# A change to a kernel

A Trainium2 kernel in raw Bass. Each change is traced through the code before it is run; then its result is given, and at the end why.

## The inputs

From the reference program:

~~~python
D_MODEL = 1024
BATCH = 1
SEQ = 256
DEPTH = 2
DEC_BATCH = 8
DEC_SEQ = 1
PAST_LEN = 256
PAGE_SIZE = 128
N_HEADS = 4
HEAD_DIM = 64
V_DIM = 2 * HEAD_DIM
QK_W = N_HEADS * 2 * HEAD_DIM
ATTN_W = N_HEADS * V_DIM
POOL_WINDOWS = (2, 4, 8, 16)
N_POOL_GROUPS = len(POOL_WINDOWS)
POOL_W = D_MODEL // 2
POOL_GROUP_W = POOL_W // N_POOL_GROUPS
POOL_BUF = max(POOL_WINDOWS) - 1
N_BRANCH = 2
IN_COLS = 2 * QK_W + ATTN_W + POOL_W + N_BRANCH * D_MODEL
N_BUCKETS = 32
MAX_DISTANCE = 128
D_FF = 2816
N_EXPERTS = 8
TOP_K = 2
D_EXPERT = 3584
N_DENSE = (DEPTH + 1) // 2
N_MOE = DEPTH // 2
Q_BLOCK = 128
EPS = 1e-6
kernel_name = "hybrid_diffattn_pool_gated_decoder_step"
F32 = jnp.float32
_drawn_inputs = setup_inputs
def setup_inputs(seed: int = 0) -> dict:
    key = jax.random.key(seed)
    ks = iter(jax.random.split(key, 40))
    def nrm(shape, scale):
        return jax.random.normal(next(ks), shape, F32) * scale
    n_pages = PAST_LEN // PAGE_SIZE
    n_used = DEC_BATCH * n_pages
    n_phys = n_used + max(1, n_used // 4)
    perm = jax.random.permutation(next(ks), n_phys)
    page_table = perm[:n_used].reshape(DEC_BATCH, n_pages).astype(jnp.int32)
    D = D_MODEL
    return {
        "x_prompt": nrm((BATCH, SEQ, D), 1.0),
        "x_sample": nrm((DEC_BATCH, DEC_SEQ, D), 1.0),
        "c_prompt": nrm((BATCH, D), 1.0),
        "c_sample": nrm((DEC_BATCH, D), 1.0),
        "cache_k": nrm((DEPTH, n_phys, PAGE_SIZE, N_HEADS, 2, HEAD_DIM), 1.0),
        "cache_v": nrm((DEPTH, n_phys, PAGE_SIZE, N_HEADS, V_DIM), 1.0),
        "state_pool": nrm((DEPTH, DEC_BATCH, POOL_BUF, POOL_W), 1.0),
        "page_table": page_table,
        "rel_bias": nrm((N_BUCKETS, N_HEADS), 0.5),
        "w_ada": nrm((DEPTH, D, 6 * D), 0.5 * D ** -0.5),
        "b_ada": nrm((DEPTH, 6 * D), 0.02),
        "g_mix": 1.0 + nrm((DEPTH, D), 0.02),
        "g_ffn": 1.0 + nrm((DEPTH, D), 0.02),
        "w_in": nrm((DEPTH, D, IN_COLS), D ** -0.5),
        "q_norm": 1.0 + nrm((DEPTH, 2, HEAD_DIM), 0.02),
        "k_norm": 1.0 + nrm((DEPTH, 2, HEAD_DIM), 0.02),
        "diff_lambda": nrm((DEPTH, 4, HEAD_DIM), 0.1),
        "subln": 1.0 + nrm((DEPTH, V_DIM), 0.02),
        "w_pool": nrm((DEPTH, N_POOL_GROUPS, POOL_GROUP_W, POOL_GROUP_W), POOL_GROUP_W ** -0.5),
        "pool_scale": 1.0 + nrm((DEPTH, POOL_W), 0.1),
        "w_branch": nrm((DEPTH, ATTN_W + POOL_W, D), (ATTN_W) ** -0.5),
        "w_out": nrm((DEPTH, D, D), D ** -0.5),
        "w_ff_gate": nrm((N_DENSE, D, D_FF), D ** -0.5),
        "w_ff_up": nrm((N_DENSE, D, D_FF), D ** -0.5),
        "w_ff_down": nrm((N_DENSE, D_FF, D), D_FF ** -0.5),
        "w_router": nrm((N_MOE, D, N_EXPERTS), D ** -0.5),
        "w_exp_gate": nrm((N_MOE, N_EXPERTS, D, D_EXPERT), D ** -0.5),
        "w_exp_up": nrm((N_MOE, N_EXPERTS, D, D_EXPERT), D ** -0.5),
        "w_exp_down": nrm((N_MOE, N_EXPERTS, D_EXPERT, D), D_EXPERT ** -0.5),
    }
def setup_inputs(seed=0):
    import zlib
    import numpy as np
    out = dict(_drawn_inputs(seed))
    spreads = {}
    factors = {'g_mix': 2.958,
     'g_ffn': 4.344,
     'q_norm': 7.171,
     'k_norm': 3.015,
     'diff_lambda': 2.977,
     'subln': 6.955}
    for name, (base, spread) in spreads.items():
        noise = np.random.default_rng([zlib.crc32(name.encode()), seed]).standard_normal(out[name].shape)
        drawn = base * np.exp(spread * noise) if base else spread * noise
        out[name] = __import__('jax').numpy.asarray(drawn.astype(out[name].dtype))
    for name, factor in factors.items():
        out[name] = (out[name] * factor).astype(out[name].dtype)
    return out
~~~

## The kernel

This version passes the check below. Parts that the changes do not touch are left out, as marked.

~~~python
from collections import namedtuple
from contextlib import ExitStack
import numpy as np
import concourse.bass as bass
from concourse import mybir
F32 = mybir.dt.float32
I32 = mybir.dt.int32
ALU = mybir.AluOpType
ACT = mybir.ActivationFunctionType
AX = mybir.AxisListType
P = 128
LAYERS = 2
D = 1024
DC = D // P
S = 256
NS = 8
T = S + NS
NC = 1 + NS
# ... lines 19 to 33 left out
E = 8
CAP = 96
BODY = 7
BODIES = FE // P // BODY
WIDE = BODY * P
SLICE = WIDE // 4
TILES = CAP // 32
TURNS = E * BODIES
# ... lines 42 to 61 left out
    half = BUCKETS // 2
# ... lines 63 to 65 left out
def constants():
    c = np.zeros((P, CW), np.float32)
    def put(name, a):
# ... lines 69 to 88 left out
    put("slot", np.tile(np.arange(CAP), (P, 1)))
    put("slot_col", np.arange(P).reshape(P, 1) % 32 + 32 * np.arange(TILES).reshape(1, TILES))
    put("first", np.tile(np.arange(8, 0, -1), (P, 1)))
# ... lines 92 to 94 left out
    put("fold", np.tile(np.eye(32)[:, 0:E], (4, 1)))
# ... lines 96 to 99 left out
    put("inv", np.tile(i.reshape(1, 64), (P, 1)))
# ... lines 101 to 103 left out
        self.engine, self.sem, self.n = engine, sem, 0
# ... lines 105 to 108 left out
def build(nc, A, O, const_in):
    ctx = ExitStack()
    with ctx:
# ... lines 112 to 115 left out
        bank = [ctx.enter_context(nc.psum_tensor(f"bank{i}", [P, 512], F32)) for i in range(8)]
# ... lines 117 to 121 left out
        mod = sb("mod", [P, 48, NC])
# ... lines 123 to 135 left out
        zeros = sb("zeros", [P, 256])
# ... lines 137 to 144 left out
        def layout(parts, at=0):
# ... lines 146 to 157 left out
        def const(name, rows=P):
            return cst[0:rows, CO[name][0]:CO[name][1]]
        ident, ones, halves, before = const("ident"), const("ones"), const("halves"), const("before")
        inv_count = const("inv").rearrange("p (g t) -> p g t", g=H)
        PRO = layout([("x_tok", [P, 2, D]), ("xs_tok", [NS, D]), ("c_tok", [NC, D]), ("c_act", [NC, D]),
# ... lines 163 to 165 left out
        ATT = layout([("q_raw", [P, H, T]), ("qz", [P, 2, H, S]), ("q_s", [P, H, NS]), ("kT", [P, H, T]),
                      ("vT", [P, H, T]), ("u_ext", [P, H, BUF + S]), ("u_s", [P, H, NS]), ("u_last", [P, H, 23]),
                      ("yT", [P, H, T]), ("gate", [P, GC, T]), ("v_tok", [P, 2, 512]), ("k_tok", [P, 2, 512]),
# ... lines 169 to 173 left out
        oT = ATT["q_raw"]
        q_wide = [ATT["gate"].rearrange("p a b -> p (a b)")[:, 8 * T:8 * T + 2048].rearrange("p (b n) -> p b n", b=4),
                  sq[:, :, :].rearrange("p a b -> p (a b)")[:, 0:2048].rearrange("p (b n) -> p b n", b=4)]
        o_sq = ATT["prob"].rearrange("p a b -> p (a b)")[:, 0:2 * T].rearrange("p (a b) -> p a b", a=2)
        scr_a = sq[:, :, :].rearrange("p a b -> p (a b)")[:, 0:4 * 271].rearrange("p (g t) -> p g t", g=4)
# ... lines 179 to 189 stand in the diff
        x_tok_s = flat["silu"][0:NS, 0:D]
        gate_tok = flat["act"][:, 0:D]
        gate_tok_s = flat["h_tok"][0:NS, 2 * D:3 * D]
        picked = [[v[:, i * D:(i + 1) * D] for i in range(2)] + [flat["h_tok"][0:NS, j * D:(j + 1) * D]]
                  for j, v in enumerate((hT_flat, sq_flat))]
# ... lines 195 to 200 stand in the diff
        def slot(s):
            if s < RING:
                return ring[:, s, :, :]
            return extra[:, s - RING, :].rearrange("p (c n) -> p c n", c=DC)
        def wide(s):
# ... lines 206 to 212 left out
        def pair_cols(s):
            return ring[:, s:s + 2, :, :].rearrange("p s c n -> p (s c n)").rearrange("p (c n) -> p c n", c=DC)
        def pair(s):
            return ring[:, s:s + 2, :, :].rearrange("p s c n -> p s (c n)")
        h_rows = nc.dram_tensor("h_rows", [E * T, D], F32, kind="Internal").ap()
# ... lines 218 to 224 stand in the diff
                 exp_out a_ready a_mm aT_out av_mm o_out raw_s_mm raw_s_out top_s_ready exp_s_out prob_s_ready a_s_mm
                 a_s_out o_s_out o_square o_sum_mm o_root o_ready d_ready pool_mm y_ready branch_out x_new silu_out
                 act_out y_mm y_added route_mm logits_out sel_ready rank_mm routed h_got_mm h_got_out put_y_mm
                 final_mm final_out stored dve_step kv_used v_turned eps_set h_scaled pb_mm pb_out w_pool_in pooled
                 exp_two v_out_u got_ready gu_used d_used gu_mm silu_e act_e turned y_out put_ready routing_mm
                 wide_out turn_mm turn_out all_up_mm all_act_raw all_y_mm all_added all_cmb_mm all_cmb h_put
                 h_in_ready y_stored y_kept y_got scaled gate_mm gate_tok_out out_stored""".split()
# ... lines 232 to 304 left out
        def experts(dve, step, f, act_t, silu, add_f, read_mod):
# ... lines 306 to 309 left out
            dve.tensor_copy(F["wt_wide"], bank[6][:, 0:T]).then_inc(s.logits_kept, 1)
# ... lines 311 to 328 left out
            dve.tensor_tensor(F["sel"][:, 0:3, :], F["sel"][:, 0:3, :], valid.to_broadcast([P, 3, E]), ALU.mult).then_inc(s.sel_ready, 1)
# ... lines 330 to 369 left out
            dve.tensor_tensor(F["wt"], F["wt"], key, ALU.add).then_inc(s.wt_ready, 1)
            base = Step(dve, s.scaled)
# ... lines 372 to 378 left out
                    dve.scalar_tensor_tensor(out=F["put"][:, t, :], in0=bank[5][:, 0:T],
                                             scalar=const("slot_col")[:, t:t + 1], in1=F["wt_wide"],
                                             op0=ALU.is_equal, op1=ALU.mult).then_inc(s.put_ready, 1)
            def add_picked(i):
                rows = min(P, T - i * P)
                x = x_tok[:, i, :] if i < 2 else x_tok_s
                gate = gate_tok if i < 2 else gate_tok_s
                for j in range(2):
                    base(dve.scalar_tensor_tensor(out=picked[j][i], in0=picked[j][i], scalar=m[0:rows, i, j:j + 1], in1=gate,
                                                  op0=ALU.mult, op1=ALU.mult))
                    base(dve.tensor_tensor(x, x, picked[j][i], ALU.add))
            most = dve.value_load(most_i[0:1, 0:1], min_val=0, max_val=T)
            with dve.If(most < CAP + 1):
                for m_ in range(TURNS):
                    e, b = m_ // BODIES, m_ % BODIES
                    for t in range(TILES):
                        dve.wait_ge(s.silu_e, TILES * m_ + t + 1)
                        if m_:
                            dve.wait_ge(s.turned, TILES * (m_ - 1) + t + 1)
                        dve.tensor_tensor(F["act_tok"][:, t, :].rearrange("p (i n) -> p n i", i=BODY),
                                          bank[t][:, SLICE:2 * SLICE].rearrange("p (n i) -> p n i", i=BODY),
                                          F["silu_tok"][:, t, :].rearrange("p (n i) -> p n i", i=BODY),
                                          ALU.mult).then_inc(s.act_e, 1)
                    if m_ >= 2:
                        dve.wait_ge(s.d_used, BODY * (m_ - 1))
                    for t in range(TILES):
                        dve.wait_ge(s.act_e, TILES * m_ + t + 1)
                        dve.transpose(F["actT"][:, m_ % 2, t, :], F["act_tok"][:, t, :]).then_inc(s.turned, 1)
# ... lines 407 to 409 left out
                            dve.tensor_copy(dst, src[0:E, 0:T]).then_inc(s.turn_out, 1)
                    if b == 2 and e < E - 1:
                        read_rows(e + 1)
                    if e == E - 1:
                        if b == 1:
# ... lines 415 to 431 stand in the diff
                    base(dve.tensor_tensor(y_out[0:NS, 2, n], bank[(6, 7, 3, 4)[q]][0:NS, 0:S], gate_tok_s[:, n], ALU.mult))
                    dve.tensor_tensor(y_out[0:NS, 2, n], y_out[0:NS, 2, n], x_tok_s[:, n], ALU.add).then_inc(s.final_out, 1)
            with dve.Else():
                dve.wait_ge(s.tok_out, 6)
                dve.wait_ge(s.h_put, 16 * 6)
                step(dve.memset(f, 0.0))
                for dst, src in ((F["rankT"], bank[7]), (F["wtT"], bank[5])):
                    dve.wait_ge(s.turn_mm, 1)
                    dve.tensor_copy(dst, src[0:E, 0:T]).then_inc(s.turn_out, 1)
                for e in range(E):
# ... lines 442 to 444 left out
                with dve.Fori(0, E) as e:
                    with dve.Fori(0, BODIES) as b:
                        n = e * BODIES + b
                        for c in range(BODY):
                            dve.wait_ge(s.silu_e, n * BODY + (c + 1))
                            if c < BODY - 1:
                                dve.wait_ge(s.all_up_mm, n * (BODY - 1) + (c + 1))
# ... lines 452 to 454 left out
                            dve.wait_ge(s.all_act_raw, n * BODY + (c + 1))
                            dve.tensor_tensor(act_t[:, c, :], act_t[:, c, :], all_cmb[:, bass.ds(e, 1), :].rearrange("p e n -> p (e n)"),
                                              ALU.mult).then_inc(s.act_e, 1)
                        for j in range(DC):
                            if j < DC - 1:
                                dve.wait_ge(s.all_y_mm, n * (DC - 1) + (j + 1))
                            else:
                                dve.wait_ge(s.d_used, n * BODY + BODY)
# ... lines 463 to 467 left out
                for i in range(3):
                    rows = min(P, T - i * P)
                    for half in range(2):
# ... lines 471 to 474 left out
                        elif i == 1:
                            r.then_inc(s.final_out, 2)
                        else:
                            r.then_inc(s.final_out, 2)
        @block.sync
        def _(sp):
            cached = []
            for n, (key, src) in enumerate(stream):
                if key[0] in PAIRED:
                    if key[2] % 2 == 0:
                        if n >= RING:
                            sp.wait_ge(s.pages_used, freed(n + 1 - RING))
                        sp.dma_start(pair_cols(n % RING), src).then_inc(page_in[n % RING], 16)
                    continue
                if n >= RING:
                    sp.wait_ge(s.pages_used, freed(n - RING))
                if key[0] != "v":
                    sp.dma_start(slot(n % RING), src).then_inc(page_in[n % RING], 16)
                    continue
                if not cached:
                    sp.wait_ge(s.inputs_in, INPUTS)
                    cached = [sp.value_load(table[0:1, i:i + 1], min_val=0, max_val=PHYS - 1) for i in range(NS * PAGES)]
                for j in range(PAGES):
                    sp.dma_start(wide(n % RING)[:, 512 * j:512 * j + 512],
                                 A["cache_v"][key[1]][bass.ds(cached[PAGES * key[2] + j], 1)].rearrange(
                                     "o p h e -> (o p) (h e)")).then_inc(page_in[n % RING], 16)
            def gate_up_pages(m):
                e, b = m // BODIES, m % BODIES
                for r in range(DC):
                    for half, w in ((0, A["w_exp_gate"]), (1, A["w_exp_up"])):
                        at = eslot[2 * r + half]
                        if m:
                            sp.wait_ge(s.gu_used, DC * (m - 1) + r + 1)
                        else:
                            sp.wait_ge(s.pages_used, STRAIGHT - RING + 2 * r + 2)
                        sp.dma_start(wide(at)[:, 0:WIDE],
                                     w[0, e, r * P:(r + 1) * P, b * WIDE:(b + 1) * WIDE]).then_inc(page_in[at], 16)
            def down_pages(m):
                e, b = m // BODIES, m % BODIES
                rows = A["w_exp_down"][0, e, b * WIDE:(b + 1) * WIDE, :].rearrange("(p i) d -> p (i d)", i=BODY)
                for i in range(0, BODY, 2):
                    n = min(2, BODY - i)
                    at = eslot[2 * DC + i]
                    if m:
                        sp.wait_ge(s.d_used, BODY * (m - 1) + i + n)
                    elif at < RING:
                        sp.wait_ge(s.pages_used, STRAIGHT - RING + 2 * DC + i + n)
                    else:
                        sp.wait_ge(s.x_new, 3 * DC)
                        sp.wait_ge(s.pooled, LAYERS)
                    sp.dma_start(run(at, n), rows[:, i * D:(i + n) * D]).then_inc(page_in[at], 16)
            for m in range(TURNS):
                gate_up_pages(m)
                if m:
                    down_pages(m - 1)
            down_pages(TURNS - 1)
            for half in range(2):
                n = slice(512 * half, 512 * half + 512)
                sp.wait_ge(s.final_out, 2 * half + 2)
                sp.dma_start(O[0][0].rearrange("(i p) d -> p i d", p=P)[:, :, n], y_out[:, 0:2, n]).then_inc(s.out_stored, 16)
            sp.wait_ge(s.final_out, 8)
            sp.dma_start(O[1].rearrange("b t d -> (b t) d"), y_out[0:NS, 2, :]).then_inc(s.out_stored, 16)
            sp.wait_ge(s.out_stored, 16 * 3)
        @block.gpsimd
        def _(pool):
            rows = PRO["vec_a"], PRO["vec_b"]
            for dst, src in (
                    (rows[0][0:96, :], A["b_ada"].rearrange("l (j p) -> (l j) p", p=P)),
# ... lines 543 to 548 left out
                pool.dma_start(dst, src).then_inc(s.vectors_in, 16)
            for dst, src in (
# ... lines 551 to 554 left out
                pool.dma_start(dst, src).then_inc(s.inputs_in, 16)
            pool.wait_ge(s.eps_set, 3)
            pool.dma_start(w_route[:, :, 0:E], A["w_router"][0].rearrange("(c p) e -> p c e", p=P)).then_inc(s.inputs_in, 16)
            pool.wait_ge(s.inputs_in, INPUTS)
            page = [pool.value_load(table[0:1, i:i + 1], min_val=0, max_val=PHYS - 1) for i in range(NS * PAGES)]
            stores = 0
            for l in range(LAYERS):
                for b in range(NS):
                    pool.dma_start(O[7][l, b:b + 1, 0:BUF - 1, :], A["state_pool"][l, b:b + 1, 1:BUF, :]).then_inc(s.stored, 16)
# ... lines 564 to 570 left out
            for l in range(LAYERS):
# ... lines 572 to 583 left out
                for i in range(NS * PAGES):
                    if i == KV_RING:
                        pool.wait_ge(s.ks_ready, l + 1)
                        pool.dma_start(q_rows[NS * l:NS * l + NS, :], ATT["qs_tok"]).then_inc(s.q_kept, 16)
                        pool.wait_ge(s.q_kept, 16 * (l + 1))
                        pool.dma_start(q_wide[0], q_rows[NS * l:NS * l + 4, :].partition_broadcast(P)).then_inc(s.q_low_in, 16)
                        pool.wait_ge(s.d_ready, l + 1)
                        pool.dma_start(q_wide[1], q_rows[NS * l + 4:NS * l + NS, :].partition_broadcast(P)).then_inc(s.q_high_in, 16)
# ... lines 592 to 608 left out
                if l == 0:
                    pool.wait_ge(s.eps_set, 3)
                    for e in range(E):
                        for rows in h_rows[e * T:e * T + CAP, :], y_rows[e * CAP:(e + 1) * CAP, :]:
                            pool.dma_start(rows.rearrange("r (a n) -> r a n", a=4),
                                           zeros[0:CAP, :].unsqueeze(1).broadcast_to([CAP, 4, 256])).then_inc(s.stored, 16)
                            stores += 1
            pool.wait_ge(s.routed, 2)
            pool.wait_ge(s.tok_out, 12)
            for i in range(3):
                rows = min(P, T - i * P)
                for j in range(2):
                    pool.indirect_dma_start(h_rows, bass.IndirectOffsetOnAxis(ap=row_of[0:rows, j, i:i + 1], axis=0),
                                            FFN["h_tok"][0:rows, i, :], None).then_inc(s.h_put, 16)
# ... lines 623 to 631 left out
        def _(act):
            act.dma_start(PRO["c_tok"][0:1, :], A["c_prompt"]).then_inc(s.c_in, 16)
            act.dma_start(PRO["c_tok"][1:NC, :], A["c_sample"]).then_inc(s.c_in, 16)
            act.dma_start(cst[:, 0:2 * P], const_in[:, 0:2 * P]).then_inc(s.c_in, 16)
            act.dma_start(PRO["x_tok"], A["x_prompt"][0].rearrange("(i p) d -> p i d", p=P)).then_inc(s.tokens_in, 16)
            act.dma_start(PRO["xs_tok"], A["x_sample"].rearrange("b t d -> (b t) d")).then_inc(s.tokens_in, 16)
            act.dma_start(cst[:, 2 * P:WHOLE], const_in[:, 2 * P:WHOLE]).then_inc(s.rest_in, 16)
            act.dma_start(cst[0:NS, WHOLE:CW], const_in[0:NS, WHOLE:CW]).then_inc(s.rest_in, 16)
            act.wait_ge(s.c_in, 16 * 3)
# ... lines 641 to 645 left out
            def norm(n):
# ... lines 647 to 659 left out
                if n == 2 * LAYERS - 1:
                    act.wait_ge(s.pooled, LAYERS)
                    for i in range(3):
                        rows = min(P, T - i * P)
                        x = x_tok[:, i, :] if i < 2 else x_tok_s
                        for half in range(2):
                            act.wait_ge(s.tok_mm, 2 * i + half + 1)
                            act.copy(x[:, 512 * half:512 * half + 512], bank[2 * i + half][0:rows, :]).then_inc(s.tok_out, 1)
# ... lines 668 to 671 left out
            for l in range(LAYERS):
# ... lines 673 to 706 left out
                def read_k(i):
# ... lines 708 to 710 left out
                    act.copy(ATT["k_tok"][:, i, :], bank[7 - i][:, :]).then_inc(s.k_out, 1)
                def read_a(h):
# ... lines 713 to 715 left out
                    act.copy(ATT["aT"][:, h % 2, :], bank[h % 2][:, 0:384]).then_inc(s.aT_out, 1)
# ... lines 717 to 720 left out
                for g in range(GC):
# ... lines 722 to 727 left out
                    act.wait_ge(s.pages_used, used_up("z", l, 16 + g))
                    if g == 8:
                        act.wait_ge(s.raw_ready, NS * l + 4)
                    act.activation(ATT["gate"][:, g, :], bank[2 + g % 2][:, 0:T], ACT.Tanh, scale=0.5).then_inc(s.gate_out, 1)
# ... lines 732 to 759 left out
                if l == 0:
                    touch(ACT.Silu)
                    k = 0
                    for n in FF_GROUPS:
                        for c in range(n):
                            act.wait_ge(s.pages_used, used_up("gate", 0, k))
                            if c == 0:
                                act.wait_ge(s.act_out, k) if k else act.wait_ge(s.pooled, 1)
                            act.activation(FFN["silu"][:, c, :], bank[c % 2][:, 0:T], ACT.Silu).then_inc(s.silu_out, 1)
                            k += 1
                else:
                    touch(ACT.Exp)
                    for half in range(2):
                        act.wait_ge(s.tok_mm, 6 + half + 1)
                        for i in range(3):
                            rows = min(P, T - i * P)
                            act.copy(FFN["h_tok"][0:rows, i, :].rearrange("p (g r n) -> p r g n", g=4, r=DC)[:, 4 * half:4 * half + 4, :, :],
                                     bank[2 * i + half][0:rows, :].rearrange("p (r g n) -> p r g n", r=4, g=4)).then_inc(s.tok_out, 1)
                    act.wait_ge(s.logits_out, 1)
                    act.activation(FFN["max"][:, :, 3:4], FFN["max"][:, :, 3:4], ACT.Exp).then_inc(s.exp_two, 1)
                    touch(ACT.Silu)
                    act.wait_ge(s.routed, 1)
                    def read_y(e):
                        act.wait_ge(s.d_used, BODY * BODIES * (e + 1))
                        if e:
                            act.wait_ge(s.y_stored, 64 * e)
                        act.copy(FFN["y"][:, 0:2, :], bank[3][:, :].rearrange("p (t n) -> p t n", t=2)).then_inc(s.y_out, 1)
                        act.copy(FFN["y"][:, 2, :], bank[4][:, 0:S]).then_inc(s.y_out, 1)
                    def store_y(e):
                        act.wait_ge(s.y_out, 2 * (e + 1))
                        for q in range(4):
                            act.dma_start(y_rows[e * CAP:(e + 1) * CAP, q * S:(q + 1) * S].rearrange("(t r) n -> r t n", t=TILES),
                                          FFN["y"][32 * q:32 * q + 32, :, :]).then_inc(s.y_stored, 16)
                    def load_h(e):
                        if e == 1:
                            act.wait_ge(s.h_put, 16 * 6)
                        else:
                            act.wait_ge(s.h_got_out, TILES * e)
                        for g in range(4):
                            act.dma_start(h_in[32 * g:32 * g + 32, :, :],
                                          h_rows[e * T:e * T + CAP, g * S:(g + 1) * S].rearrange("(t r) n -> r t n", t=TILES)
                                          ).then_inc(s.h_in_ready, 16)
                    most = act.value_load(most_i[0:1, 0:1], min_val=0, max_val=T)
                    with act.If(most < CAP + 1):
                        for m in range(TURNS):
                            e, b = m // BODIES, m % BODIES
                            for t in range(TILES):
                                if t < TILES - 1:
                                    act.wait_ge(s.gu_mm, (TILES - 1) * m + t + 1)
                                else:
                                    act.wait_ge(s.gu_used, DC * (m + 1))
                                act.activation(FFN["silu_tok"][:, t, :], bank[t][:, 0:SLICE], ACT.Silu).then_inc(s.silu_e, 1)
                            if b == 0 and e:
                                read_y(e - 1)
                                store_y(e - 1)
                            if b == 1 and e < E - 1:
                                load_h(e + 1)
                            if m == 1:
# ... lines 818 to 833 stand in the diff
                                act.wait_ge(s.gu_mm, n * BODY + (c + 1))
                                act.activation(FFN["silu"][:, c, :], bank[c % 2][:, 0:T], ACT.Silu).then_inc(s.silu_e, 1)
        @block.tensor
        def _(pe):
            used = [0]
# ... lines 839 to 847 left out
            def column(out, w, x, ready=None):
# ... lines 849 to 852 left out
                mm.then_inc(s.pages_used, 1)
            def modulation(l, n, b):
# ... lines 855 to 860 left out
                mm.then_inc(s.pages_used, 1)
            pe.wait_ge(s.c_in, 16 * 3)
# ... lines 863 to 869 left out
            pe.wait_ge(s.tokens_in, 16 * 2)
            for c in range(DC):
# ... lines 872 to 875 left out
                pe.transpose(bank[2 + c % 4][:, S:T], PRO["xs_tok"][:, c * P:(c + 1) * P], ident[0:NS, 0:NS]).then_inc(s.x_mm, 1)
            for n in range(4, 8):
                modulation(0, n, 0)
            pe.wait_ge(s.vectors_in, VECTORS)
            pe.transpose(bank[6][:, 0:112], PRO["vec_a"], ident[0:112, 0:112])
            pe.transpose(bank[6][:, 112:142], PRO["vec_b"], ident[0:30, 0:30]).then_inc(s.vec_mm, 1)
            def sums(n):
                if n % 2:
                    pe.wait_ge(s.sq_added, n // 2 + 1)
# ... lines 885 to 893 left out
            for n in range(8, 16):
                modulation(0, n, 0)
                if n in (13, 14):
                    if n == 13:
                        pe.wait_ge(s.inputs_in, INPUTS)
# ... lines 899 to 904 left out
            pe.wait_ge(s.rest_in, 16 * 2)
# ... lines 906 to 915 left out
            for l in range(LAYERS):
# ... lines 917 to 922 left out
                def z(i):
# ... lines 924 to 940 left out
                    mm.then_inc(s.pages_used, 1)
# ... lines 942 to 971 left out
                def values(b):
# ... lines 973 to 985 left out
                    mm.then_inc(s.pages_used, 1)
# ... lines 987 to 1080 left out
                for j in range(8):
# ... lines 1082 to 1086 left out
                    mm.then_inc(s.pages_used, 1)
                out_bank = (0, 1, 6)
                for j in range(8):
# ... lines 1090 to 1096 left out
                    mm.then_inc(s.pages_used, 1)
# ... lines 1098 to 1106 left out
                def full_down(n, k, adds):
                    downs = [page("down", l, k + c) for c in range(n)]
                    for j in range(DC):
                        if j >= 3 or adds:
                            pe.wait_ge(s.y_added, adds + max(j - 2, 0))
                        for c in range(n):
# ... lines 1113 to 1116 left out
                            if j == DC - 1:
                                mm.then_inc(s.pages_used, 1)
# ... lines 1119 to 1127 left out
            for i in range(3):
                rows = min(P, T - i * P)
                for half in range(2):
# ... lines 1131 to 1133 left out
                    t.then_inc(s.tok_mm, 1)
            def turn_h(c):
# ... lines 1136 to 1138 left out
                if c % 4 == 3:
                    tr.then_inc(s.tok_mm, 1)
# ... lines 1141 to 1147 left out
            pe.wait_ge(s.tok_out, 6)
# ... lines 1149 to 1155 left out
            pe.wait_ge(s.logits_kept, 1)
# ... lines 1157 to 1166 left out
            pe.matmul(bank[6][:, 320:320 + 4 * E], before, FFN["sel"][:, :, :].rearrange("p i e -> p (i e)"), start=True, stop=False,
                      skip_group_check=True)
            for j in range(3):
                mm = pe.matmul(bank[6][:, 320 + (j + 1) * E:320 + 4 * E].rearrange("p (i e) -> p i e", e=E), ones,
                               FFN["sel"][:, j, :].unsqueeze(1).broadcast_to([P, 3 - j, E]), start=False, stop=(j == 2),
# ... lines 1172 to 1175 left out
            def turn_routing():
                for src, dst in ((FFN["rank"], bank[7]), (FFN["wt"], bank[5])):
                    for i in range(3):
                        rows = min(P, T - i * P)
                        t = pe.transpose(dst[0:E, i * P:i * P + rows], src[0:rows, i, :], ident[0:rows, 0:rows])
# ... lines 1181 to 1183 left out
            def gather():
                pe.wait_ge(s.got_ready, 3)
                pe.wait_ge(s.tok_out, 12)
                for t in range(TILES):
                    for i in range(3):
                        rows = min(P, T - i * P)
                        for g in range(4):
                            mm = pe.matmul(bank[3 + t][32 * g:32 * g + 32, 0:S],
                                           FFN["got"][0:rows, i, 32 * t:32 * t + 32],
                                           FFN["h_tok"][0:rows, i, g * S:(g + 1) * S],
# ... lines 1194 to 1205 stand in the diff
                    if samples:
                        mm = pe.transpose(bank[5 + c // 4][0:NS, (c % 4) * P:(c % 4 + 1) * P], mod[:, 40 + c, 1:NC], ident)
                    else:
                        mm = pe.matmul(bank[5 + c // 4][:, (c % 4) * P:(c % 4 + 1) * P],
# ... lines 1210 to 1215 stand in the diff
                for r in range(DC):
                    at = eslot[2 * r]
                    pe.wait_ge(page_in[at], landed[at] + 16 * (m + 1))
                    pe.wait_ge(page_in[at + 1], landed[at + 1] + 16 * (m + 1))
                    w = pair(at)[:, :, 0:WIDE]
                    for t in range(TILES):
                        if r == 0 and m:
                            pe.wait_ge(s.act_e, TILES * (m - 1) + t + 1)
                        if r == 0 and m % BODIES == 0:
                            pe.wait_ge(s.h_got_out, TILES * e + t + 1)
                        for g in range(4):
                            mm = pe.matmul(bank[t][32 * g:32 * g + 32, 0:2 * SLICE].rearrange("p (s n) -> p s n", s=2),
                                           tokens[:, t, 32 * r:32 * r + 32], w[:, :, SLICE * g:SLICE * (g + 1)],
                                           start=(r == 0), stop=(r == DC - 1), skip_group_check=True)
                        if r == DC - 1 and t < TILES - 1:
                            mm.then_inc(s.gu_mm, 1)
                    mm.then_inc(s.gu_used, 1)
            def down_turn(m):
                e = m // BODIES
                if m % BODIES == 0:
                    if e:
                        pe.wait_ge(s.y_out, 2 * e)
                pe.wait_ge(s.turned, TILES * (m + 1))
                for i in range(BODY):
# ... lines 1240 to 1242 left out
                    for t in range(TILES):
                        for q in range(4):
                            mm = pe.matmul(bank[3 + t // 2][32 * q:32 * q + 32, (t % 2) * S:(t % 2 + 1) * S],
                                           FFN["actT"][:, m % 2, t, 32 * i:32 * i + 32], wide(at)[:, q * S:(q + 1) * S],
                                           start=(m % BODIES == 0 and i == 0 and t != 1), stop=(m % BODIES == BODIES - 1 and i == BODY - 1),
                                           skip_group_check=True)
# ... lines 1249 to 1263 stand in the diff
            pe.wait_ge(s.routed, 1)
            most = pe.value_load(most_i[0:1, 0:1], min_val=0, max_val=T)
            with pe.If(most < CAP + 1):
                for m in range(TURNS + 1):
                    if m < TURNS:
                        gate_up_turn(m)
                    if m == 0:
                        pe.wait_ge(s.wt_ready, 1)
# ... lines 1272 to 1279 left out
            with pe.Else():
                pe.wait_ge(s.h_got_out, TILES)
                pe.wait_ge(s.wt_ready, 1)
                turn_routing()
                pe.wait_ge(s.turn_out, 2)
                for e in range(E):
                    if e:
                        pe.wait_ge(s.all_cmb, e)
                    pe.matmul(bank[7][:, 0:T], chosen(e), FFN["wtT"], start=True, stop=True).then_inc(s.all_cmb_mm, 1)
                with pe.Fori(0, E) as e:
                    with pe.Fori(0, BODIES) as b:
                        n = e * BODIES + b
                        for c in range(BODY):
                            if c >= 2:
                                pe.wait_ge(s.act_e, n * BODY + (c - 1))
# ... lines 1295 to 1308 left out
                        pe.wait_ge(s.act_e, n * BODY + BODY)
                        for j in range(DC):
                            if j >= 4:
                                pe.wait_ge(s.all_added, n * DC + (j - 3))
                            for i in range(BODY):
# ... lines 1314 to 1318 left out
                                if j == DC - 1:
                                    mm.then_inc(s.d_used, 1)
# ... lines 1321 to 1332 left out
        def _(dve):
# ... lines 1334 to 1339 left out
            dve.memset(zeros[:, :], 0.0).then_inc(s.eps_set, 1)
# ... lines 1341 to 1356 left out
            dve.wait_ge(s.inputs_in, INPUTS)
            step(dve.tensor_copy(PRO["rb_rows"].rearrange("p (b h m) -> p b h m", b=NS, h=H),
                                 PRO["rb"].unsqueeze(1).unsqueeze(3).broadcast_to([BUCKETS + 1, NS, H, 2])))
            dve.tensor_copy(PRO["rb_wide"], PRO["rb"].unsqueeze(2).broadcast_to([BUCKETS + 1, H, P])).then_inc(s.wide_ready, 1)
# ... lines 1361 to 1393 left out
            def read_mod(l, b, first, last, spare, n=16):
                at = S * (first // 8 % 2) if n == 8 else 0
                dve.wait_ge(s.pages_used, used_up("ada", l, last))
# ... lines 1397 to 1407 left out
            for l in range(LAYERS):
# ... lines 1409 to 1425 left out
                def read_z(i):
                    dve.wait_ge(s.pages_used, used_up("z", l, i))
# ... lines 1428 to 1461 left out
                def past_scores(b):
                    dve.wait_ge(s.q_low_in if b < 4 else s.q_high_in, 16 * (l + 1))
# ... lines 1464 to 1542 left out
                def sample_weights():
# ... lines 1544 to 1546 left out
                    dve.tensor_copy(ATT["new_wide"], prob_s[:, PAST:PAST + 1].to_broadcast([64, P])).then_inc(s.prob_s_ready, 1)
# ... lines 1548 to 1596 left out
                for half in range(2):
                    dve.wait_ge(s.pages_used, used_up("v", l, 4 * half + 3))
# ... lines 1599 to 1618 left out
                for j in range(8):
                    dve.wait_ge(s.pb_mm, 8 * l + j + 1)
                    gate = ATT["gate"][:, 8 + j, :]
# ... lines 1622 to 1626 left out
                for j in range(8):
                    dve.wait_ge(s.pages_used, used_up("branch", l, j))
                    step(dve.scalar_tensor_tensor(out=hT[:, j, :], in0=ATT["gate"][:, j, :], scalar=1.0, in1=bank[4 + j % 2][:, 0:T],
                                                  op0=ALU.add, op1=ALU.mult))
                    dve.tensor_tensor(hT[:, j, :], hT[:, j, :], ATT["gate"][:, 8 + j, :], ALU.add).then_inc(s.branch_out, 1)
                dve.wait_ge(s.mod_out, 3 * l + 3)
                for j in range(8):
                    dve.wait_ge(s.pages_used, used_up("out", l, j))
# ... lines 1635 to 1695 left out
~~~

## The check

Each version is built for the chip and then run in the instruction-level simulator with its race detector on. The run must end, and the outputs must be finite and agree with the reference within bounds. A version can fail by a data race, a semaphore race, a deadlock, NaN or inf, wrong values, a read of memory that it has not written, or a refusal by the build. The simulator fills memory that was never written with NaN and refuses most reads of bytes that still belong to an earlier tile.

## Change 1, to the kernel above

~~~diff
--- before.py
+++ after.py
@@ -179,11 +179,13 @@
         scr_b = sq[:, :, :].rearrange("p a b -> p (a b)")[:, 4 * 271:7 * 271].rearrange("p (g t) -> p g t", g=3)
         FFN = layout([("extra", [P, EXTRA, D]), ("silu", [P, BODY, T]), ("act", [P, BODY, T]), ("fT", [P, DC, T]),
                       ("h_tok", [P, 3, D]), ("h_got", [P, TILES, DC * 32]), ("y", [P, TILES, S]), ("got", [P, 3, CAP]),
-                      ("put", [P, TILES, T]), ("silu_tok", [P, TILES, SLICE]), ("act_tok", [P, TILES, SLICE]),
+                      ("put", [P, TILES, T]), ("silu_act", [P, 2 * TILES * SLICE]),
                       ("actT", [P, 2, TILES, SLICE]), ("wt_wide", [P, T]), ("rankT", [E, T]), ("wtT", [E, T]),
                       ("logit", [P, 3, E]), ("rank", [P, 3, E]), ("sel", [P, 4, E]), ("wt", [P, 3, E]),
                       ("one", [P, 3, E]), ("two", [P, 3, E]), ("key", [P, 3, E]), ("max", [P, 3, 4]),
                       ("most", [P, 1]), ("tmp_s", [P, DC, NS])])
+        FFN["silu_tok"], FFN["act_tok"] = (
+            FFN["silu_act"][:, i * TILES * SLICE:(i + 1) * TILES * SLICE].rearrange("p (t n) -> p t n", t=TILES) for i in range(2))
         flat = {n: FFN[n].rearrange("p a b -> p (a b)") for n in ("fT", "silu", "act", "h_tok")}
         hT_flat, sq_flat, xT_flat = (v[:, :, :].rearrange("p a b -> p (a b)") for v in (hT, sq, xT))
         x_tok = flat["fT"][:, 0:2 * D].rearrange("p (i d) -> p i d", i=2)
@@ -195,6 +197,7 @@
         h_in = xT_flat[:, 0:TILES * S].rearrange("p (t n) -> p t n", t=TILES)
         h_got = [FFN["h_got"], xT_flat[:, TILES * S:2 * TILES * S].rearrange("p (t n) -> p t n", t=TILES)]
         all_cmb = FFN["h_tok"].rearrange("p a b -> p (a b)")[:, 0:E * T].rearrange("p (e n) -> p e n", e=E)
+        y_gated = FFN["silu_act"][:, 0:TILES * S].rearrange("p (t n) -> p t n", t=TILES)
         y_out = layout([("y_out", [P, 3, D])])["y_out"]
         most_i = sb("most_i", [P, 1], I32)
         extra = FFN["extra"]
@@ -218,7 +221,7 @@
         y_rows = nc.dram_tensor("y_rows", [E * CAP, D], F32, kind="Internal").ap()
         q_rows = nc.dram_tensor("q_rows", [LAYERS * NS, 512], F32, kind="Internal").ap()
         bias_dram = nc.dram_tensor("bias_rows", [P, H * WL], F32, kind="Internal").ap()
-        names = """logits_kept wt_ready sq_added q_kept q_low_in q_high_in inputs_in vectors_in tokens_in rest_in tok_mm tok_out c_in pages_used
+        names = """y_gated logits_kept wt_ready sq_added q_kept q_low_in q_high_in inputs_in vectors_in tokens_in rest_in tok_mm tok_out c_in pages_used
                  silu_c c_mm c_out x_mm x_out vec_mm vec_out wide_ready bias_mm bias_out bias_wrote lam_exp state_mm
                  state_out mod_out square_out sum_mm root_out h_ready z_out gate_out qk_square qk_sum_mm qk_root
                  qk_ready qs_mm ks_ready raw_ready v_mm v_out k_mm k_out vs_mm vs_out score_mm score_out top_ready
@@ -415,17 +418,22 @@
                             make_put()
                         if b == 2:
                             dve.wait_ge(s.y_got, 16 * 6)
-                            dve.wait_ge(s.gate_tok_out, 4)
+                            dve.wait_ge(s.gate_tok_out, 5)
                             add_picked(0)
                         if b == 3:
                             add_picked(1)
                             add_picked(2)
+                dve.wait_ge(s.d_used, BODY * TURNS)
+                gate = zeros[:, 0:S].unsqueeze(1)
+                dve.tensor_tensor(y_gated[:, 0:2, :], bank[3][:, :].rearrange("p (t n) -> p t n", t=2),
+                                  gate.broadcast_to([P, 2, S]), ALU.mult).then_inc(s.y_gated, 1)
+                dve.wait_ge(s.y_out, 2 * E - 1)
+                dve.tensor_tensor(y_gated[:, 2, :], bank[4][:, 0:S], zeros[:, 0:S], ALU.mult).then_inc(s.y_gated, 1)
                 for q in range(4):
                     n = slice(S * q, S * q + S)
                     dve.wait_ge(s.put_y_mm, 2)
-                    base(dve.tensor_tensor(y_out[:, 0:2, n], bank[(0, 1, 2, 5)[q]][:, :].rearrange("p (i n) -> p i n", i=2),
-                                           gate_tok[:, n].unsqueeze(1).broadcast_to([P, 2, S]), ALU.mult))
-                    dve.tensor_tensor(y_out[:, 0:2, n], y_out[:, 0:2, n], x_tok[:, :, n], ALU.add).then_inc(s.final_out, 1)
+                    dve.tensor_tensor(y_out[:, 0:2, n], bank[(0, 1, 2, 5)[q]][:, :].rearrange("p (i n) -> p i n", i=2),
+                                      x_tok[:, :, n], ALU.add).then_inc(s.final_out, 1)
                 for q in range(4):
                     n = slice(S * q, S * q + S)
                     dve.wait_ge(s.put_y_mm, 3)
@@ -818,16 +826,22 @@
                                 for half in range(2):
                                     act.wait_ge(s.gate_mm, half + 1)
                                     act.copy(gate_tok[:, 512 * half:512 * half + 512], bank[5 + half][:, :]).then_inc(s.gate_tok_out, 1)
+                                act.wait_ge(s.gate_mm, 3)
+                                act.copy(zeros[:, 0:S], bank[7][:, 0:S]).then_inc(s.gate_tok_out, 1)
                             if m == 2:
                                 for half in range(2):
-                                    act.wait_ge(s.gate_mm, 2 + half + 1)
+                                    act.wait_ge(s.gate_mm, 3 + half + 1)
                                     act.copy(gate_tok_s[:, 512 * half:512 * half + 512], bank[5 + half][0:NS, :]).then_inc(s.gate_tok_out, 1)
                             if b == 1 and e == E - 1:
                                 act.wait_ge(s.y_stored, 64 * (E - 1))
                                 act.sem_inc(s.y_kept, 1)
                                 act.wait_ge(s.routing_mm, 1)
                                 act.copy(FFN["wt_wide"], bank[6][:, 0:T]).then_inc(s.wide_out, 1)
-                        read_y(E - 1)
+                        act.wait_ge(s.d_used, BODY * TURNS)
+                        act.wait_ge(s.y_stored, 64 * (E - 1))
+                        act.copy(FFN["y"][:, 2, :], bank[4][:, 0:S]).then_inc(s.y_out, 1)
+                        act.wait_ge(s.y_gated, 1)
+                        act.copy(FFN["y"][:, 0:2, :], bank[3][:, :].rearrange("p (t n) -> p t n", t=2)).then_inc(s.y_out, 1)
                     with act.Else():
                         with act.Fori(0, TURNS) as n:
                             for c in range(BODY):
@@ -1194,12 +1208,12 @@
                                            start=(i == 0), stop=(i == 2), skip_group_check=True)
                     mm.then_inc(s.h_got_mm, 1)
             def spread_routing(e):
-                pe.wait_ge(s.gate_tok_out, 4)
+                pe.wait_ge(s.gate_tok_out, 5)
                 pe.matmul(bank[5][:, 0:T], chosen(e), FFN["rankT"], start=True, stop=True)
                 pe.matmul(bank[6][:, 0:T], chosen(e), FFN["wtT"], start=True, stop=True).then_inc(s.routing_mm, 1)
             def spread_gate(samples):
                 if samples:
-                    pe.wait_ge(s.gate_tok_out, 2)
+                    pe.wait_ge(s.gate_tok_out, 3)
                 else:
                     pe.wait_ge(s.turn_out, 2)
                 for c in range(DC):
@@ -1210,6 +1224,12 @@
                                        mod[:, 40 + c, 0:1].to_broadcast([P, P]), ident, start=True, stop=True)
                     if c % 4 == 3:
                         mm.then_inc(s.gate_mm, 1)
+                if not samples:
+                    for c in range(DC):
+                        q = c // 2
+                        mm = pe.matmul(bank[7][32 * q:32 * q + 32, (c % 2) * P:(c % 2 + 1) * P],
+                                       mod[:, 40 + c, 0:1].to_broadcast([P, 32]), ident, start=True, stop=True)
+                    mm.then_inc(s.gate_mm, 1)
             def gate_up_turn(m):
                 e = m // BODIES
                 tokens = h_got[e % 2]
@@ -1249,15 +1269,19 @@
                     mm.then_inc(s.d_used, 1)
             def scatter():
                 pe.wait_ge(s.put_ready, TILES)
-                pe.wait_ge(s.y_out, 2 * E)
                 pe.wait_ge(s.act_e, TILES * TURNS)
                 for i in range(3):
                     rows = min(P, T - i * P)
+                    y = y_gated if i < 2 else FFN["y"]
                     for t in range(TILES):
+                        if i == 0:
+                            pe.wait_ge(s.y_gated, t // 2 + 1)
+                        if i == 2 and t == 0:
+                            pe.wait_ge(s.y_out, 2 * E)
                         for q in range(4):
                             b, at = ((0, 1, 2, 5)[q], S * i) if i < 2 else ((6, 7, 3, 4)[q], 0)
                             mm = pe.matmul(bank[b][0:rows, at:at + S], FFN["put"][32 * q:32 * q + 32, t, i * P:i * P + rows],
-                                           FFN["y"][32 * q:32 * q + 32, t, :], start=(t == 0), stop=(t == TILES - 1),
+                                           y[32 * q:32 * q + 32, t, :], start=(t == 0), stop=(t == TILES - 1),
                                            skip_group_check=True)
                     mm.then_inc(s.put_y_mm, 1)
             gather()
~~~

### Trace

1. The hunks, in order.
- Layout: `silu_tok` and `act_tok` become the two halves of one `silu_act`.
- `y_gated`: a new view of `silu_act[:, 0:TILES * S]`.
- A new semaphore `y_gated`.
- Vector: the `gate_tok_out` wait goes 4 to 5; two new products read banks 3 and 4 with `zeros` into `y_gated`; the prompt epilogue loses its gate multiply.
- Scalar: at `m == 1` a copy of `bank[7]` into `zeros`; sample waits on `gate_mm` shift by one; `read_y(E - 1)` is replaced by two reordered copies.
- Tensor: `gate_tok_out` waits 4 to 5 and 2 to 3.
- Tensor: eight new matmuls into `bank[7]`, one more `gate_mm` increment.
- `scatter`: `y_gated` is the operand for `i < 2`; the `y_out` wait moves to `i == 2`.

2. Constants. With 3584 expert columns, `BODIES` = 3584/128/7 = 4, `TURNS` = 32, `SLICE` = 896/4 = 224, `TILES` = 3. `silu_act` holds 2·3·224 = 1344 floats, the sum of the two old entries, so SBUF does not grow. `y_gated` takes 768 floats: all 672 of `silu_tok` and the first 96 of `act_tok`.

3. Is `y_gated` written while those bytes are live? The first product follows `dve.wait_ge(s.d_used, BODY * TURNS)` = 224. The last `down_turn` (m = 31) starts after `pe.wait_ge(s.turned, TILES * (m + 1))` = 96. Each transpose followed `wait_ge(s.act_e, ...)`, up to 96, and each multiply followed `silu_e`, up to 96. So every write and read of `silu_tok` and `act_tok` has completed when `d_used` reaches 224. That chain closes it.

4. The new matmuls. `c` = 0 writes `bank[7][0:32, 0:128]`, `c` = 1 `[0:32, 128:256]`, `c` = 4 `[64:96, 0:128]`, `c` = 7 `[96:128, 128:256]`. Together they cover `[0:128, 0:256]`, exactly what `act.copy(zeros[:, 0:S], bank[7][:, 0:S])` reads. Does the second `start=True` in a quadrant spoil the first block? The Trainium skill, "PSUM — Partial Sum Buffer", states that the flag clears written-bits, not data; each matmul here is a complete group and nothing accumulates. The outputs start at partitions 0, 32, 64, 96, the legal column-tile positions, all with the full 128 contraction rows.

5. Values. Element `[32q + r, (c % 2)·128 + n]` equals `mod[n, 40 + c, 0]`, the gate of feature 128c + n = 256q + (c % 2)·128 + n. `down_turn` puts slot 32t + r, feature 256q + n, at `bank[3 + t // 2][32q + r, (t % 2)·S + n]`. The two layouts match, so `y_gated[32q + r, t, n]` is y times the gate of its own feature. The prompt gate is the same for all prompt tokens, so gating before the scatter equals gating after. Sample rows (`i == 2`) still take ungated `FFN["y"]` and the `gate_tok_s` multiply.

6. Is `bank[7]` free? `turn_routing` writes the rank there and Vector copies it out with `turn_out`; `spread_gate` for the prompt waits `turn_out` 2 first. The next printed write is `scatter` at `i == 2`, after `y_out` 16, an increment of Scalar made long after its copy. Lines 1272 to 1279, which place the calls, are left out.

7. Counts. `gate_mm`: prompt 1, 2, new 3; samples 4, 5. Scalar waits 1, 2, 3 at m = 1 and `3 + half + 1` = 4, 5 at m = 2. `gate_tok_out`: 1, 2, 3 at m = 1, then 4, 5. The sample `spread_gate` waits 3, covering the reads of banks 5 and 6; `spread_routing` and `add_picked` wait 5, the total. Each semaphore has one incrementing engine. Vector's wait for 5 also covers the write of `zeros` (increment 3) before its reads.

8. Is `zeros` overwritten while the zero-fill DMAs still read it? They are issued by `pool` at `l == 0` and increment `stored`; no printed wait on `stored` exists, and pool lines 572 to 608 are left out. Scalar's order at m = 1 (e = 0, b = 1) is `load_h(1)` and then the `if m == 1` block, and `load_h(1)` begins with `act.wait_ge(s.h_put, 16 * 6)`. The six `h_put` DMAs are issued later by the same `pool` queue. The Trainium skill, "DMA: Bandwidth & Descriptors", states that all 16 engines post the increment for such a DMA, that one software queue is allocated, and that when a later descriptor of a queue completes an earlier one has finished reading, though not writing. Only the reading of `zeros` matters here, so `h_put` 96 covers it. `load_h(1)` also reads the `h_rows` rows that one of those fills writes, so it depends on that fill's completion already.

9. Banks 3 and 4 at the end. `read_y(0..6)` leave `y_out` at 14. After `d_used` 224, Vector reads bank 3 while Scalar reads bank 4: different banks. Scalar's copy makes `y_out` 15 = `2 * E - 1`, which releases Vector's read of bank 4. Vector's first product makes `y_gated` 1, which releases Scalar's read of bank 3, giving `y_out` 16. Each bank has one reader at a time. A cycle? Both first reads depend only on `d_used` and `y_stored`, so neither waits on the other.

10. The waits of the removed `read_y(7)`: `d_used` 7·4·8 = 224 and `y_stored` 64·7 = 448. Both are restated before the first write to `FFN["y"]`.

11. `scatter`. At i = 0, t = 0 and 1 wait `y_gated` 1 (tiles 0 and 1 written), t = 2 waits 2. i = 1 follows with both seen. The targets, banks 0, 1, 2, 5, are released by `act_e` 96 and `put_ready` 3; the moved `y_out` wait guarded banks 3, 4 and `FFN["y"]`, which only i = 2 touches. At i = 2, `y_out` 16 covers Scalar's reads and its writes of `y`; `y_gated` 2, seen at i = 0, covers Vector's reads of banks 3 and 4.

12. Epilogue and operands. The remaining add reads a bank after `put_y_mm` 2 and `x_tok`, whose last update in `add_picked` goes through `base`; the class `Step` is mostly left out. The dropped `base` guarded the multiply-then-add on `y_out`, which no longer exists. `final_out` still gains 4 + 4 = 8. Each new Vector product has one PSUM input and one SBUF input, all float32 from partition 0. The `Else` branches touch neither `y_gated` nor the changed waits in their printed lines.

13. Weighing. Counts agree, layouts match, and each bank hand-over has its wait. The riskiest new access is Scalar's write into `zeros` against the earlier zero-fill DMAs; `act.wait_ge(s.h_put, 16 * 6)` in `load_h(1)` closes it. A data race reported there is the main residual risk. The forecast is a pass.

Verdict before the run: it passes the check (chance of passing: 82 in 100).

### Result

The version passed the check. It also gave the right result on a Trainium2 chip.

## Why change 1 passed

A near version failed with a data race:

~~~text
PsumBankConflict: PSUM bank conflict (core 0): Activation READ(bank3) and the earlier DVE READ(bank3) both use PSUM bank 3, partitions 0-31, and nothing orders them: the earlier instruction is DVE instruction #955 and engine Activation is only synchronized with DVE instructions through #946.
Prior Instruction I-15384 : DVE TensorTensor wait:S[d_used]>=224 out=[dt.float32@area_set+16616:[[21600, 128], [1, 512]]] in=[dt.float32@bank3_set:[[512, 128], [1, 512]], dt.float32@zeros_set:[[256, 128], [0, 2], [1, 256]]] op=AluOpType.mult  update:S[y_gated]++1
[cut]
~~~

From that version to this one (the hunks that bear on the fault; 2 others are left out):

~~~diff
--- before.py
+++ after.py
@@ -428,16 +428,16 @@
                 dve.tensor_tensor(y_gated[:, 0:2, :], bank[3][:, :].rearrange("p (t n) -> p t n", t=2),
                                   gate.broadcast_to([P, 2, S]), ALU.mult).then_inc(s.y_gated, 1)
+                dve.wait_ge(s.y_out, 2 * E - 1)
                 dve.tensor_tensor(y_gated[:, 2, :], bank[4][:, 0:S], zeros[:, 0:S], ALU.mult).then_inc(s.y_gated, 1)
-                for i in range(2):
-                    dve.wait_ge(s.put_y_mm, i + 1)
-                    for half in range(2):
-                        n = slice(512 * half, 512 * half + 512)
-                        dve.tensor_tensor(y_out[:, i, n], bank[(0, 1, 2, 5)[2 * i + half]][:, :], x_tok[:, i, n],
-                                          ALU.add).then_inc(s.final_out, 1)
-                for half in range(2):
-                    n = slice(512 * half, 512 * half + 512)
+                for q in range(4):
+                    n = slice(S * q, S * q + S)
+                    dve.wait_ge(s.put_y_mm, 2)
+                    dve.tensor_tensor(y_out[:, 0:2, n], bank[(0, 1, 2, 5)[q]][:, :].rearrange("p (i n) -> p i n", i=2),
+                                      x_tok[:, :, n], ALU.add).then_inc(s.final_out, 1)
+                for q in range(4):
+                    n = slice(S * q, S * q + S)
                     dve.wait_ge(s.put_y_mm, 3)
-                    base(dve.tensor_tensor(y_out[0:NS, 2, n], bank[6 + half][0:NS, :], gate_tok_s[:, n], ALU.mult))
-                    dve.tensor_tensor(y_out[0:NS, 2, n], y_out[0:NS, 2, n], x_tok_s[:, n], ALU.add).then_inc(s.final_out, 2)
+                    base(dve.tensor_tensor(y_out[0:NS, 2, n], bank[(6, 7, 3, 4)[q]][0:NS, 0:S], gate_tok_s[:, n], ALU.mult))
+                    dve.tensor_tensor(y_out[0:NS, 2, n], y_out[0:NS, 2, n], x_tok_s[:, n], ALU.add).then_inc(s.final_out, 1)
             with dve.Else():
                 dve.wait_ge(s.tok_out, 6)
@@ -837,5 +838,9 @@
                                 act.wait_ge(s.routing_mm, 1)
                                 act.copy(FFN["wt_wide"], bank[6][:, 0:T]).then_inc(s.wide_out, 1)
-                        read_y(E - 1)
+                        act.wait_ge(s.d_used, BODY * TURNS)
+                        act.wait_ge(s.y_stored, 64 * (E - 1))
+                        act.copy(FFN["y"][:, 2, :], bank[4][:, 0:S]).then_inc(s.y_out, 1)
+                        act.wait_ge(s.y_gated, 1)
+                        act.copy(FFN["y"][:, 0:2, :], bank[3][:, :].rearrange("p (t n) -> p t n", t=2)).then_inc(s.y_out, 1)
                     with act.Else():
                         with act.Fori(0, TURNS) as n:
~~~

The tightest place is the end of the expert loop, where banks 3 and 4 gain a second reader. The rule comes from the Trainium skill, "PSUM — Partial Sum Buffer": two engines on one bank and quadrant at once collide, reads against reads included. The message agrees with it.

The near version kept `read_y(E - 1)`. Its copy out of `bank[3]` is released by `d_used` at 7·4·8 = 224, the same value as Vector's `wait:S[d_used]>=224` on I-15384, so nothing ordered the two reads of bank 3. In the kernel before the change Vector did not read bank 3 at that point, so `read_y(E - 1)` had it alone.

The passing version crosses the order. After `d_used` 224 Vector reads bank 3 and Scalar reads bank 4. `act.wait_ge(s.y_gated, 1)` holds Scalar's read of bank 3 until Vector's first product completes; this is the line the message asks for. `dve.wait_ge(s.y_out, 2 * E - 1)`, 15 after 14 increments from seven `read_y` calls, holds Vector's read of bank 4 until Scalar's copy completes. The near version lacked that wait too, so bank 4 would likely conflict as well (not run). Neither first read waits on the other engine's new increment, so no cycle forms.

The trace in hindsight. No step that decides the result is found false. Step 8 misstates one detail: of pool lines 572 to 608 only 572 to 583 and 592 to 608 are left out, and the lines between are printed and hold no wait on `stored`. Step 9 decided it: it gave banks 3 and 4 one reader at a time through `y_gated` 1 and `y_out` 15, the waits the near version lacked. Step 13 ranked the write into `zeros` above that hand-over as the risk. Step 8 rested on left-out pool code and on DMA queue order; step 6 on the left-out placement of `spread_gate`; step 12 on the left-out class `Step`. The result settles the open doubt of step 13 for the check: no race was reported on `zeros`. It does not show which wait orders that write, and one right result on the chip does not prove the order.

To carry over. When a change adds a second engine as reader of a PSUM bank that another engine already evacuates, check that the two reads are ordered against each other bank by bank; a shared wait on the producer's semaphore releases both at once.
